# A change to a kernel

A Trainium2 kernel in raw Bass. Each change is traced through the code before it is run; then its result is given, and at the end why.

## The inputs

From the reference program:

~~~python
D_MODEL = 1024
BATCH = 1
SEQ = 256
DEPTH = 2
HEAD_DIM = 64
N_HEAD_SLOTS = D_MODEL // HEAD_DIM
MIX_WIDTH = N_HEAD_SLOTS * HEAD_DIM
HEADS_PER_MIXER = N_HEAD_SLOTS // 2
KV_HEADS = 2
GROUP = HEADS_PER_MIXER // KV_HEADS
HQ = HEADS_PER_MIXER * HEAD_DIM
KVW = KV_HEADS * HEAD_DIM
Q_BLOCK = 128
NSA_CMP_LEN = 32
NSA_CMP_STRIDE = 16
NSA_SEL_LEN = 64
NSA_SEL_TOP = 8
NSA_WINDOW = 512
NSA_FORCE = 1e4
SWA_WINDOW = 128
MOBA_BLOCK = 256
MOBA_TOP = 3
MOBA_Q_CHUNK = 32
REL_BUCKETS = 32
REL_MAX_DIST = 128
D_FF = ((8 * D_MODEL // 3 + 255) // 256) * 256
RMS_EPS = 1e-6
NEG = -1e30
AB_WIDTH = HQ + 6 * KVW + 3 * HEADS_PER_MIXER + HQ + 2 * KVW
CD_WIDTH = HQ + 2 * KVW + 3 * HQ
N_EVEN = (DEPTH + 1) // 2
N_ODD = DEPTH // 2
DEPTH_2 = 1
MIX_WIDTH_2 = D_MODEL
D_CONV = MIX_WIDTH_2 // 2
D_SSM = MIX_WIDTH_2 - D_CONV
CONV_HEAD_DIM = 64
CONV_HEADS = D_CONV // CONV_HEAD_DIM
CONV_WIDTH = 3
SSM_GROUP_CH = 16
SSM_GROUPS = D_SSM // SSM_GROUP_CH
SSM_STATE = 64
N_MOD = 9
def setup_inputs(seed=0):
    out = dict(first_inputs(seed))
    for name, value in second_inputs(seed + 1).items():
        if name != "x":
            out[name + "_2"] = value
    return out
def setup_inputs(seed=0):
    import zlib
    import numpy as np
    out = dict(_drawn_inputs(seed))
    spreads = {}
    factors = {'swa_sinks': 8.0,
     'b_mod_2': 3.171,
     'ffn1_norm_2': 8.0,
     'mix_norm_2': 3.829,
     'lambda_re_2': 64.0,
     'lambda_im_2': 29.6,
     'log_dt_2': 40.12,
     'ssm_b_re_2': 42.832,
     'ssm_b_im_2': 39.384,
     'ssm_c_re_2': 44.232,
     'ssm_c_im_2': 34.904,
     'glu_b_2': 56.613,
     'out_norm_conv_2': 35.513,
     'out_norm_ssm_2': 32.341,
     'ffn2_norm_2': 8.0}
    for name, (base, spread) in spreads.items():
        noise = np.random.default_rng([zlib.crc32(name.encode()), seed]).standard_normal(out[name].shape)
        drawn = base * np.exp(spread * noise) if base else spread * noise
        out[name] = __import__('jax').numpy.asarray(drawn.astype(out[name].dtype))
    for name, factor in factors.items():
        out[name] = (out[name] * factor).astype(out[name].dtype)
    return out
~~~

## The kernel

This version passes the check below. Parts that the changes do not touch are left out, as marked.

~~~python
import math
from contextlib import ExitStack
import numpy as np
import concourse.bass as bass
from concourse import mybir
NEG = -1e30
RAW, HL, AHEAD = 5, 6, 4
COLS, HALF = 2048, 1024
WORK0, NWORK = 4, 4
LNEXP = "natural_log_exp_and_others"
def small_items():
    return [("mb", 168), ("nw", 64), ("f1n", 8), ("mxn", 8), ("f2n", 8), ("fin", 8),
# ... lines 13 to 29 left out
    def ffn(tag):
        out = []
        for j in range(22):
            out.append(("w", (tag, "in", j)))
            if j >= 2 and j % 2 == 0:
                out.append(("w", (tag, "dn", (j - 2) // 2)))
        return out + [("w", (tag, "dn", 10))]
# ... lines 37 to 59 left out
    def up(self, *events, by=1):
        self.n += by
        for ev in events:
            self.value[ev] = self.n
        return self.sem, by
    def at(self, event):
        return self.sem, self.value.get(event, 1) if Tally.counting else self.value[event]
    def now(self):
        return self.sem, self.n
# ... lines 69 to 74 left out
    def wait_ge(self, sem, v):
        if v > self.met.get(id(sem), 0):
            self.met[id(sem)] = v
            self.e.wait_ge(sem, v)
class Banks:
# ... lines 80 to 83 left out
        self.idle, self.bank, self.before, self.holder = list(range(self.n)), {}, {}, {}
    def take(self, key):
        i = self.idle.pop(0)
        self.bank[key], self.before[key], self.holder[i] = i, self.holder.get(i), key
        return i
    def give(self, key):
        self.idle.append(self.bank[key])
# ... lines 91 to 128 left out
        for _ in range(n):
# ... lines 130 to 135 left out
def build(nc, xT, small, vecs, ssm, consts, firsts, WS, scratch, out):
# ... lines 137 to 139 left out
    O = mybir.AluOpType
    F = mybir.ActivationFunctionType
# ... lines 142 to 150 left out
    with ctx:
        def sb(name, shape, dt=fp32):
            return ctx.enter_context(nc.sbuf_tensor(name, shape, dt))
        def tally(name):
            return Tally(nc, ctx, name)
        PS = ctx.enter_context(nc.psum_tensor("PS", [128, 8, 512], fp32))
# ... lines 157 to 162 left out
        TMP = sb("TMP", [128, 8, 256])
        SQ = sb("SQ", [128, 8, 256])
        HH = sb("HH", [128, 8, 256], f32r)
        HLo = sb("HLo", [128, 8, 256], f32r)
# ... lines 167 to 170 left out
        means2 = sb("means2", [128, 128])
        MV = sb("MV", [128, 168])
        AV = sb("AV", [128, 8])
        GV = sb("GV", [128, 8])
# ... lines 175 to 184 stand in the diff
        P, A, D, G = tally("pe_done"), tally("act_done"), tally("dve_done"), tally("pool_done")
        IN = [tally(f"chunk{i}") for i in range(RAW)]
        SMALL, XIN, FIRST, CONST = tally("small_in"), tally("x_in"), tally("first_in"), tally("const_in")
        CIN, C2IN = tally("c_in"), tally("cond_in")
# ... lines 189 to 194 stand in the diff
        def C(n):
            o, w = co[n]
            return CN[:, o:o + w]
        def FI(n):
            return SC[:, 10752 + fo[n][0]:10752 + fo[n][0] + fo[n][1]]
        def bank(key):
            return PS[:, WORK0 + banks.bank[key], :]
        def acc_tile(n):
            return PS[:, n // 2, (n % 2) * 256:(n % 2) * 256 + 256]
# ... lines 204 to 209 left out
        def flat(a):
            return a.rearrange("p a b -> p (a b)")
# ... lines 212 to 218 left out
        FMT = SC[:, 0:3328].rearrange("p (t n) -> p t n", t=13)
# ... lines 220 to 222 left out
        DUP = SC[:, 11904:12928].rearrange("p (s g n) -> p s g n", s=2, g=2)
        sqf = flat(SQ[:, :, :])
# ... lines 225 to 230 left out
        ge = sqf[0:24, 1400:1656]
# ... lines 232 to 235 left out
        H2 = [(HH[:, k, :], HLo[:, k, :]) for k in range(8)]
# ... lines 237 to 250 left out
        stick_flat = [(SC[:, 11904:12672], SC[:, 6656:7424], SC[:, 7424:8192]),
                      (sqf[:, 0:768], sqf[:, 768:1536], flat(TMP[:, 0:3, :]))]
        stick_cube = [[x.rearrange("p (h n) -> p h n", h=2) for x in f] for f in stick_flat]
        Wv = [WVT[:, i, :] for i in range(22)]
        rr = Wv[20]
# ... lines 256 to 280 stand in the diff
            idle = [0]
            opened = set()
            def mm(o, l, r, start, stop):
                return e.matmul(o, l, r, start=start, stop=stop, skip_group_check=True)
            def freed(key):
                return D.at(("free", key)) if ("free", key) in D.value else A.at(("free", key))
            def take(key):
                i = banks.take(key)
                last = banks.before[key]
                if last is not None and last[0] != "idle":
                    w.wait_ge(*freed(last))
                return PS[:, WORK0 + i, :]
# ... lines 293 to 299 left out
            def busy(n):
                idle[0] += 1
                key = ("idle", idle[0])
                ps = take(key)
                w.wait_ge(*G.at("zeros"))
                for i in range(2 * n):
                    mm(ps[:, 0:256], zb[:, 0:128], zb, True, True)
                banks.give(key)
# ... lines 308 to 316 left out
            def mm3(o, wt, src, k, start, stop, tag):
                w.wait_ge(*A.at(("hh", tag, k)))
                mm(o, wt[0], src[0], start, False)
# ... lines 320 to 327 stand in the diff
                        wt = [x.rearrange("p (t k n) -> p t k n", t=nt // 2, k=kt) for x in weight(key, half)]
                        for k in range(kt):
                            i = mm3(ps[:, h * 256:(h + 1) * 256], [x[:, t, k, :] for x in wt], src[k], k,
                                    h == 0 and k == 0, k == kt - 1, tag)
                        evs = [used(key, half)] if nt == 2 or h == 1 else []
                        i.then_inc(*P.up(("lin", key, pr), *evs))
                    banks.give((key, pr))
            def linear_tm(o, key, half, ks, wt, start, stop):
# ... lines 336 to 342 left out
                i.then_inc(*P.up(("lin", key, half), used(key, half)))
# ... lines 344 to 367 left out
            def total(ps, k, n, tag, first, last):
                w.wait_ge(*(G if ("total", tag, k) in G.value else D).at(("total", tag, k)))
                x = mm(ps[:, 0:256], means[:, :] if n == 1024 else means2[:, :], SQ[:, k, :], first, last)
                if last:
                    x.then_inc(*P.up(("sum", tag)))
# ... lines 373 to 395 left out
            def ffn(tag, slow):
# ... lines 397 to 409 left out
                for j in range(22):
# ... lines 411 to 413 left out
                    if j == 0:
                        wt.append([x.rearrange("p (k n) -> p k n", k=8) for x in weight(key, 1)])
                        turns = [(g, k) for k in range(8) for g in range(2)]
# ... lines 417 to 598 left out
            def stick_scores(g):
                for i in range(2):
                    hs = slice(i * 64, i * 64 + 64)
                    q, kk = FMT[hs, 4 + g, :], FMT[hs, 8 + g, :]
# ... lines 603 to 629 left out
            drain("cd", CD)
            linear_out("cdo")
# ... lines 632 to 692 stand in the diff
                for k in ks:
# ... lines 694 to 700 stand in the diff
            for k in (0, 2):
# ... lines 702 to 710 stand in the diff
            add_gated("end", 160)
            banks.give(("xs", "end"))
        def act(e):
            w = Waits(e)
            walk = Walk(plan, units, where, order)
            def fn(o, a, f, **k):
                return e.activation(o, a, f, **k)
            def high(us):
                for j, h in us:
                    if plan[j][0] == "w":
# ... lines 721 to 724 left out
                        fn(HI[:, s % HL, :], raw_half(j, h), F.Copy).then_inc(*A.up(("hi", s)))
            def use(key, half):
                high(walk.weight(key, half))
                walk.done(key, half)
# ... lines 729 to 746 left out
            def evacuate(key, dst, ev):
                w.wait_ge(*P.at(("lin", key, 0)))
                fn(dst, bank((key, 0)), F.Copy).then_inc(*A.up(("free", (key, 0)), ev))
# ... lines 750 to 763 left out
            def squares(tag, src, ready, n=8, SQ=SQ):
                for k in range(n):
                    w.wait_ge(*ready(k))
                    fn(SQ[:, k, :], src(k), F.Square).then_inc(*A.up(("sq", tag, k)))
# ... lines 768 to 780 left out
            def ffn(tag, slow):
# ... lines 782 to 923 left out
            def stick_scores(g):
                zf, af, lf = stick_flat[g % 2]
# ... lines 926 to 931 left out
            def stick_sums(g):
                zf, af, lf = stick_flat[g % 2]
# ... lines 934 to 949 left out
            add_normed("f1", "cdo", 64)
            w.wait_ge(*C2IN.at("cond"))
            fn(CB[:, :], CB[:, :], F.Silu).then_inc(*A.up("cact"))
# ... lines 953 to 971 stand in the diff
                evacuate(("in2", n), flat(U[:, 2 * n:2 * n + 2, :]), "u" if n else "u0")
            for n in range(6):
# ... lines 974 to 993 stand in the diff
                for h in range(2):
                    j = 2 * pr + h
# ... lines 996 to 1002 stand in the diff
            for j in range(4):
                w.wait_ge(*D.at(("yn", j)))
# ... lines 1005 to 1011 stand in the diff
            modulate("f3", 144, 152)
            ffn("f3", lambda j: None)
            add_gated("end", 160)
            root("end", 0)
        def dve(e):
# ... lines 1017 to 1037 left out
            def use(key, half):
                low(walk.weight(key, half))
                walk.done(key, half)
# ... lines 1041 to 1045 left out
                e.scalar_tensor_tensor(q, ps[:, 0:256], 1e-6, r, O.add, O.mult).then_inc(*D.up(("free", ("xs", tag))))
# ... lines 1047 to 1074 left out
            def total(tag, k, SQ=SQ):
                w.wait_ge(*A.at(("sq", tag, k + 1)))
                e.tensor_tensor(SQ[:, k, :], SQ[:, k, :], SQ[:, k + 1, :], O.add).then_inc(*D.up(("total", tag, k)))
# ... lines 1078 to 1198 left out
            def cmp_windows(s):
                w.wait_ge(*DUPED.at("in"))
                for hp in range(2):
                    rows = slice(hp * 64, hp * 64 + 64)
                    src = DUP[rows, s, 0, :]
# ... lines 1204 to 1210 left out
                e.scalar_tensor_tensor(s3, bank(("cs", qt))[:, 0:8 * nk].rearrange("p (h k) -> p h k", h=8), 0.125,
                                       BI[:, 0:8, bo:bo + 16 * (nk - 1) + 1:16], O.mult, O.add) \
# ... lines 1213 to 1251 left out
            def ts(o, a, x, y, f, g=None, ev=()):
                w.wait_ge(*D.now())
                if g is None:
                    e.tensor_scalar(o, a, x, None, f).then_inc(*D.up(*ev))
                else:
                    e.tensor_scalar(o, a, x, y, f, g).then_inc(*D.up(*ev))
# ... lines 1258 to 1260 left out
            def tt(o, a, b, f, ev=()):
                w.wait_ge(*D.now())
                e.tensor_tensor(o, a, b, f).then_inc(*D.up(*ev))
            def exp_exact(o, x):
# ... lines 1265 to 1276 left out
                w.wait_ge(*D.now())
                yield e.tensor_scalar(kint[:, :], kint[:, :], 23, None, O.logical_shift_left).then_inc(*D.up())
                yield tt(o, x3, kint[:, :].bitcast(fp32), O.mult)
            def rates():
# ... lines 1281 to 1288 left out
                yield ts(r_, th, 3.1415925, -3.1415925, O.min, O.max, ev=["angle"])
                w.wait_ge(*A.at("abs"))
                yield ts(c1, c1, -0.5, math.pi / 2, O.mult, O.add, ev=["cosarg"])
                yield tt(cs, s1, s1, O.mult)
# ... lines 1293 to 1301 stand in the diff
                w.wait_ge(*D.now())
                yield e.reciprocal(d1, d1).then_inc(*D.up())
                yield tt(qr, nr, S("lre"), O.mult)
                yield tt(d2, ni, S("lim"), O.mult)
# ... lines 1306 to 1325 left out
            def stick_sums(g):
                (zf, af, lf), zm = stick_flat[g % 2], stick_cube[g % 2][0]
                w.wait_ge(*A.at(("sl", g)))
                e.scalar_tensor_tensor(lf, zf, 0.0, af, O.max, O.add).then_inc(*D.up(("sf", g)))
                for i in range(2):
                    w.wait_ge(*P.at(("sc", g, i)))
                    e.tensor_tensor(zm[:, i, :], zm[:, i, :], bank(("sc", g, i))[:, 0:384], O.add) \
                        .then_inc(*D.up(("free", ("sc", g, i)), ("sz", g, i)))
# ... lines 1334 to 1342 left out
            for i in range(4):
                out_parts("cdo", i)
# ... lines 1345 to 1457 stand in the diff
            r = root("ssmy", 1)
            for j in range(4):
                e.scalar_tensor_tensor(Y[:, j, :], Y[:, j, :], S("ons")[:, j:j + 1], r, O.mult, O.mult) \
# ... lines 1461 to 1467 stand in the diff
            modulate("f3", 144, 152, S("f2n"))
            ffn("f3", iter(()))
# ... lines 1470 to 1474 left out
        def pool(e):
            w = Waits(e)
            def totals(tag):
                for k in (0, 2):
                    w.wait_ge(*A.at(("sq", tag, k + 1)))
                    e.tensor_tensor(SQ[:, k, :], SQ[:, k, :], SQ[:, k + 1, :], O.add) \
                        .then_inc(*G.up(("total", tag, k)))
# ... lines 1482 to 1488 left out
            def skewed(hh):
                skh = bass.AP(scratch.tensor, hh * 8 * 384, [[1, 128], [384, 8], [1, 256]])
                e.dma_start(BR.rearrange("p (h n) -> p h n", h=8), skh).then_inc(*SKEW.up(hh, by=16))
            e.memset(zeros[:, :], 0.0).then_inc(*G.up("zeros"))
            e.memset(means[:, :], 1.0 / 1024).then_inc(*G.up())
            e.memset(means2[:, :], 1.0 / 512).then_inc(*G.up())
            e.memset(eps[:, 0:1], 1e-6).then_inc(*G.up())
            e.memset(nones[:, :], -1.0).then_inc(*G.up("consts"))
            for q in range(2):
                w.wait_ge(*A.at(("free", ("tab", q))))
                e.dma_start(scratch[8 * q:8 * q + 8, :], vbs[q]).then_inc(*TABOUT.up(q, by=16))
# ... lines 1500 to 1504 left out
            add_normed("cd")
            w.wait_ge(*D.at(("col", 95)))
# ... lines 1507 to 1518 stand in the diff
                return e.tensor_tensor(o, a, b, f).then_inc(*G.up(*ev))
            def double(n):
                g3 = G0[:, 0:16 * n].rearrange("p (i t) -> p i t", i=16)
                prb, pib = [q.unsqueeze(2).to_broadcast([128, 16, n]) for q in (pr, pi)]
# ... lines 1523 to 1528 left out
            def square(x, y, o, p):
                tt(a1, x, x, O.mult)
                tt(a2, y, y, O.mult)
                tt(p, x, y, O.mult)
# ... lines 1533 to 1579 stand in the diff
            w = Waits(e)
            e.dma_start(CB[:, :], vecs[0:1, :].to_broadcast([128, 1024])).then_inc(*CIN.up("c", by=16))
            e.dma_start(SM[:, :], small).then_inc(*SMALL.up("in", by=16))
            for j, p in enumerate(plan):
                if j >= RAW:
                    kind, key = plan[j - RAW]
                    if kind == "mod":
                        w.wait_ge(*D.at(("col", 2 * key + 1)))
# ... lines 1588 to 1591 left out
                e.dma_start(rawt[:, j % RAW, :], WS[j]).then_inc(*IN[j % RAW].up(j, by=16))
            w.wait_ge(*D.at("result"))
            e.dma_start(out, TMP[:, :, :]).then_inc(*OUT.up("all", by=16))
# ... lines 1595 to 1606 left out
        def _(e):
            pe(e)
        @block.scalar
        def _(e):
            act(e)
        @block.vector
        def _(e):
            dve(e)
        @block.gpsimd
        def _(e):
            pool(e)
        @block.sync
        def _(e):
# ... lines 1620 to 1648 left out
def kernel(**inputs):
# ... lines 1650 to 1653 left out
    def col(v):
# ... lines 1655 to 1680 left out
    for j, (kind, key) in enumerate(plan):
# ... lines 1682 to 1685 left out
        elif key[0] in ("ab", "cd", "in2"):
# ... lines 1687 to 1689 left out
        elif key[0] in ("abo", "cdo", "o2"):
# ... lines 1691 to 1747 left out
~~~

## The check

Each version is built for the chip and then run in the instruction-level simulator with its race detector on. The run must end, and the outputs must be finite and agree with the reference within bounds. A version can fail by a data race, a semaphore race, a deadlock, NaN or inf, wrong values, a read of memory that it has not written, or a refusal by the build. The simulator fills memory that was never written with NaN and refuses most reads of bytes that still belong to an earlier tile.

## Change 1, to the kernel above

~~~diff
--- before.py
+++ after.py
@@ -175,10 +175,9 @@
         CB = sb("CB", [128, 1024])
         WVT = sb("WVT", [128, 22, 16])
         RS = sb("RS", [128, 4, 256])
-        HF = sb("HF", [128, 2, 256])
         HDH = sb("HDH", [128, 3, 256], f32r)
         HDL = sb("HDL", [128, 3, 256], f32r)
-        SIL = sb("SIL", [128, 2, 256])
+        FB = sb("FB", [128, 1024])
         SC = sb("SC", [128, 13312])
         eps = sb("eps", [128, 2])
         kint = sb("kint", [128, 16], i32)
@@ -189,6 +188,7 @@
         TABOUT, SKEW, DUPED, SSMIN, OUT = (tally("tab_out"), tally("skewed"), tally("doubled"), tally("ssm_in"),
                                            tally("out_done"))
         banks = Banks(NWORK)
+        HF, SIL = [FB[:, o:o + 512].rearrange("p (a n) -> p a n", a=2) for o in (0, 512)]
         def S(n):
             o, w = so[n]
             return SM[:, o:o + w]
@@ -256,25 +256,28 @@
         dt_, th, n_, r_, s1, c1, cs, sn = Wv[0:8]
         x1, x2, x3 = Wv[8:11]
         nr, ni, d1, d2, qr, qi = Wv[10:16]
-        turns = {32: Wv[0:2], 64: Wv[2:4], 128: Wv[4:6]}
-        TB = SC[:, 0:8192].rearrange("p (i c t) -> p i c t", i=16, c=2)
+        turn32, rho = Wv[0:2], Wv[2]
+        ar, ai = Wv[21], ni
+        tmpf = flat(TMP[:, :, :])
+        def states(x):
+            return x.rearrange("p (c i n) -> p c i n", c=2, i=16)
+        TB = SC[:, 0:2048].rearrange("p (i c t) -> p i c t", i=16, c=2)
         TR, TI = TB[:, :, 0, :], TB[:, :, 1, :]
-        BT = SC[:, 8192:9216].rearrange("p (c u s) -> p c u s", c=2, u=4)
-        CRE, CIM = SC[:, 9216:9728], SC[:, 9728:10240]
-        BB = SC[:, 10240:11264].rearrange("p (c n) -> p c n", c=2)
-        B2 = SC[:, 11264:11776]
-        BRI = SC[:, 11776:12800]
-        G0 = SC[:, 10240:12288]
-        U = SC[:, 10240:11264].rearrange("p (t n) -> p t n", t=4)
-        Z = SC[:, 11264:12288].rearrange("p (t n) -> p t n", t=4)
-        GE = SC[:, 12288:13312].rearrange("p (t n) -> p t n", t=4)
+        RA = SC[:, 2048:3072].rearrange("p (i t) -> p i t", i=16)
+        G0 = SC[:, 2048:2560]
+        CRAW = states(SC[:, 2048:3072])
+        BT = SC[:, 3072:7168].rearrange("p (c l u s) -> p c l u s", c=2, l=4, u=4)
+        CL = SC[:, 7168:11264].rearrange("p (c i l n) -> p c i l n", c=2, i=16, l=4)
+        KT = SC[:, 11264:13312].rearrange("p (u l n) -> p u l n", u=4, l=4)
+        BRAW = SC[:, 12288:13312]
+        BBF = [SC[:, 11264:12288], sqf[:, 0:1024], sqf[:, 1024:2048], sqf[:, 0:1024]]
+        BB = [states(x) for x in BBF]
+        U = FB.rearrange("p (t n) -> p t n", t=4)
+        Z = PS[:, 2:4, :].rearrange("p b (t n) -> p (b t) n", t=2)
+        GE = SQ[:, 4:8, :]
         CY, Y = TMP[:, 0:4, :], TMP[:, 4:8, :]
-        CNEG = flat(HF[:, :, :])
-        def v_slot(i):
-            return [sqf[:, (i % 2) * 1024 + q * 256:(i % 2) * 1024 + (q + 1) * 256] for q in range(4)]
-        def x_slot(i):
-            x = flat(Y) if i % 2 == 0 else flat(GE)
-            return [x[:, q * 256:(q + 1) * 256] for q in range(4)]
+        HS = [x.rearrange("p (c i t) -> p c i t", c=2, i=4)
+              for x in (tmpf[:, 1024:1536], tmpf[:, 1536:2048], sqf[:, 1536:2048], flat(RS[:, 0:2, :]))]
         def pe(e):
             w = Waits(e)
             walk = Walk(plan, units, where, order)
@@ -320,8 +323,8 @@
                 mm(o, wt[1], src[0], False, False)
                 w.wait_ge(*D.at(("hlo", tag, k)))
                 return mm(o, wt[0], src[1], False, stop)
-            def linear_fm(key, src, tag, kt, nt):
-                for pr in range(nt // 2):
+            def linear_fm(key, src, tag, kt, nt, prs=None):
+                for pr in prs or range(nt // 2):
                     ps = take((key, pr))
                     for h in range(2):
                         half, t = (2 * pr + h) * 2 // nt, (2 * pr + h) % (nt // 2)
@@ -632,61 +635,78 @@
             add_normed("f1", 64)
             modulate("f1", 80)
             def turn(j):
-                if j in (2, 3):
-                    ps = take(("turn", j - 2))
-                    w.wait_ge(*G.at("bb"))
+                if j in (5, 6, 9, 10, 13, 14, 17, 18):
+                    n, c = (j - 5) // 4, (j - 5) % 4
+                    ps = take(("turn", n, c))
+                    w.wait_ge(*D.at(("bb", n)))
                     for u in range(4):
-                        x = e.transpose(ps[:, u * 128:(u + 1) * 128], BB[:, j - 2, u * 128:(u + 1) * 128], C("ident"))
-                    x.then_inc(*P.up(("turn", j - 2)))
-                    banks.give(("turn", j - 2))
+                        x = e.transpose(ps[:, u * 128:(u + 1) * 128],
+                                        BBF[n][:, c * 512 + u * 128:c * 512 + (u + 1) * 128], C("ident"))
+                    x.then_inc(*P.up(("turn", n, c)))
+                    banks.give(("turn", n, c))
+            def lags(j):
+                if j == 11:
+                    ps = take("kk")
+                    w.wait_ge(*D.at(("cl", 2)))
+                    for i in range(16):
+                        o = ps[32 * (i % 4):32 * (i % 4) + 32, i // 4 * 96:i // 4 * 96 + 96]
+                        for c in range(2):
+                            x = mm(o, BB[0][:, c, i, :], CL[:, c, i, 0:3, :], i < 4 and c == 0, c == 1)
+                    x.then_inc(*P.up("kk"))
+                    banks.give("kk")
             ffn("f1", turn)
             add_normed("f2", 88)
             modulate("f2", 104)
-            ffn("f2", lambda j: None)
+            ffn("f2", lags)
             add_gated("in2", 112)
             modulate("in2", 128)
-            def drive(i):
-                ut, rows = i // 4, slice(32 * (i % 4), 32 * (i % 4) + 32)
-                ps = take(("drive", i))
+            def drive(b):
+                ps = take(("drive", b)).rearrange("p (u c t) -> p u c t", u=4, c=2)
+                rows = slice(32 * b, 32 * b + 32)
                 w.wait_ge(*A.at("u"))
-                mm(ps[:, 0:256], BT[rows, 0, ut, :], U[rows, ut, :], True, True)
-                mm(ps[:, 256:512], BT[rows, 1, ut, :], U[rows, ut, :], False, True).then_inc(*P.up(("drive", i)))
-                banks.give(("drive", i))
-            def emit(i):
-                ut, rows, col = i // 4, slice(32 * (i % 4), 32 * (i % 4) + 32), slice(i * 32, i * 32 + 32)
-                oo = PS[rows, ut // 2, (ut % 2) * 256:(ut % 2) * 256 + 256]
-                xs = x_slot(i)
-                w.wait_ge(*G.at(("xp", i)))
-                w.wait_ge(*D.at(("xd", i)))
-                w.wait_ge(*SSMIN.at("c"))
-                mm(oo, CRE[:, col], xs[0], ut % 2 == 0, False)
-                mm(oo, CRE[:, col], xs[1], False, False)
-                mm(oo, CNEG[:, col], xs[3], False, False)
-                mm(oo, CIM[:, col], xs[2], False, True).then_inc(*P.up(("emit", i)))
-            def wave(n):
-                for i in (2 * n - 4, 2 * n - 3):
-                    if 0 <= i < 16:
-                        emit(i)
-                for i in (2 * n, 2 * n + 1):
-                    if i < 16:
-                        drive(i)
-            for n in range(2):
+                for u in range(4):
+                    for c in range(2):
+                        for n in range(4):
+                            t = U[rows, u, 4 - n:253 - n:4] if n else U[rows, u, 0:256:4]
+                            x = mm(ps[:, u, c, min(n, 1):64], BT[rows, c, n, u, :], t, u == 0 and c == 0 and n == 0, n == 3)
+                x.then_inc(*P.up(("drive", b)))
+                banks.give(("drive", b))
+            def near(u):
+                o4, u4 = [x.rearrange("p (m j) -> p m j", j=4) for x in (acc_tile(u), U[:, u, :])]
+                w.wait_ge(*D.at("kt"))
+                w.wait_ge(*A.at("u" if u > 1 else "u0"))
+                mm(o4[:, :, 1:4], KT[:, u, 0, :], u4[:, :, 1:4], u % 2 == 0, False)
+                mm(o4[:, :, 0:1], KT[:, u, 3, :], u4[:, :, 0:1], False, False)
+                mm(o4[:, :, 2:4], KT[:, u, 1, :], u4[:, :, 1:3], False, False)
+                mm(o4[:, :, 3:4], KT[:, u, 2, :], u4[:, :, 1:2], False, False)
+            def emit(b):
+                w.wait_ge(*D.at(("h", b)))
+                for u in range(4):
+                    for n in range(4):
+                        for c in range(2):
+                            k = u % 2 * 256 + n
+                            x = mm(PS[32 * b:32 * b + 32, u // 2, k:k + 253:4], CL[:, c, 4 * u + b, n, :],
+                                   HS[b][:, c, u, :], False, c == 1)
+                x.then_inc(*P.up(("emit", b)))
+            for n in range(8):
                 linear_fm(("in2", n), H2, "in2", 8, 2)
-            wave(0)
-            for n in range(6):
-                linear_fm(("in2", 2 + n), H2, "in2", 8, 2)
-                wave(n + 1)
+                if n in (1, 2):
+                    near(2 * n - 2)
+                    near(2 * n - 1)
+                    drive(2 * n - 2)
+                    drive(2 * n - 1)
+                if n in (4, 5):
+                    emit(n - 4)
+                if n in (5, 6):
+                    emit(n - 3)
+            linear_fm(("glu", 0), H2[4:8], "glu", 4, 4, [0])
             ps = take(("xs", "conv"))
-            wave(7)
             for k in (0, 2):
                 w.wait_ge(*D.at(("total", "conv", k)))
-                x = mm(ps[:, 0:256], means2[:, :], Z[:, k, :], k == 0, k == 2)
+                x = mm(ps[:, 0:256], means2[:, :], SQ[:, k, :], k == 0, k == 2)
             x.then_inc(*P.up(("sum", "conv")))
             banks.give(("xs", "conv"))
-            wave(8)
-            wave(9)
-            busy(12)
-            linear_fm(("glu", 0), H2[4:8], "glu", 4, 4)
+            linear_fm(("glu", 0), H2[4:8], "glu", 4, 4, [1])
             def out2(n, ks):
                 key = ("o2", n // 2)
                 wt = [x.rearrange("p (k n) -> p k n", k=8) for x in split(key, n % 2)]
@@ -694,7 +714,7 @@
                     i = mm3(acc_tile(n), [x[:, k, :] for x in wt], H2[k], k, n % 2 == 0 and k == 0, k == 7, "o2")
                 if ks[-1] == 7:
                     i.then_inc(*P.up(("acc", "o2", n), used(key, n % 2)))
-            for n in range(4):
+            for n in range(6):
                 weight(("o2", n // 2), n % 2)
                 out2(n, range(4))
             ps = take(("xs", "ssmy"))
@@ -702,9 +722,9 @@
                 total(ps, k, 512, "ssmy", k == 0, k == 2)
             banks.give(("xs", "ssmy"))
             for n in range(8):
-                if n > 3:
+                if n > 5:
                     weight(("o2", n // 2), n % 2)
-                out2(n, range(4, 8) if n < 4 else range(8))
+                out2(n, range(4, 8) if n < 6 else range(8))
             add_gated("f3", 136)
             modulate("f3", 152)
             ffn("f3", lambda j: None)
@@ -953,19 +973,29 @@
             e.preload_act_table_set(LNEXP)
             modulate("f1", 72, 80)
             def turn(j):
-                if j in (2, 3):
-                    w.wait_ge(*P.at(("turn", j - 2)))
-                    fn(BT[:, j - 2].rearrange("p u s -> p (u s)"), bank(("turn", j - 2)), F.Copy) \
-                        .then_inc(*A.up(("free", ("turn", j - 2))))
+                if j in (5, 6, 9, 10, 13, 14, 17, 18):
+                    n, c = (j - 5) // 4, (j - 5) % 4
+                    w.wait_ge(*P.at(("turn", n, c)))
+                    fn(BT[:, c, n].rearrange("p u s -> p (u s)"), bank(("turn", n, c)), F.Copy) \
+                        .then_inc(*A.up(("free", ("turn", n, c)), "bt"))
+            def lags(j):
+                if j == 0:
+                    w.wait_ge(*SSMIN.at("c"))
+                    fn(CL[:, 0, :, 0, :], CRAW[:, 0], F.Copy).then_inc(*A.up())
+                    fn(CL[:, 1, :, 0, :], CRAW[:, 1], F.Copy, scale=-1.0).then_inc(*A.up("c0"))
+                if j == 12:
+                    w.wait_ge(*P.at("kk"))
+                    w.wait_ge(*G.at("kt0"))
+                    for b in range(4):
+                        rows = slice(32 * b, 32 * b + 32)
+                        fn(KT[rows, :, 0:3, rows], bank("kk")[rows, 0:384].rearrange("p (u l n) -> p u l n", u=4, l=3),
+                           F.Copy).then_inc(*A.up(("free", "kk"), "kk"))
             ffn("f1", turn)
             add_normed("f2", "f1", 88)
             modulate("f2", 96, 104)
-            ffn("f2", lambda j: None)
+            ffn("f2", lags)
             add_gated("in2", 112)
             modulate("in2", 120, 128)
-            w.wait_ge(*SSMIN.at("c"))
-            fn(CNEG, CIM, F.Copy, scale=-1.0).then_inc(*A.up("cneg"))
-            w.wait_ge(*D.at("tables"))
             for n in range(2):
                 use(("in2", n), 0)
                 use(("in2", n), 1)
@@ -974,20 +1004,21 @@
                 use(("in2", 2 + n), 0)
                 use(("in2", 2 + n), 1)
                 if n < 2:
-                    evacuate(("in2", 2 + n), flat(Z[:, 2 * n:2 * n + 2, :]), ("c", n))
-            squares("conv", lambda j: CY[:, j, :], lambda j: D.at("conv"), n=4, SQ=Z)
+                    evacuate(("in2", 2 + n), flat(CY[:, 2 * n:2 * n + 2, :]), ("c", n))
+            e.preload_act_table_set("gelu_apprx_tanh_and_others")
+            w.wait_ge(*P.at(("emit", 3)))
+            for j in range(4):
+                fn(GE[:, j, :], acc_tile(j), F.Gelu_apprx_tanh).then_inc(*A.up(("ge", j)))
+            for j in range(4):
+                w.wait_ge(*A.at(("ge", j)))
+                fn(HH[:, 4 + j, :], GE[:, j, :], F.Copy).then_inc(*A.up(("hh", "glu", j)))
+            e.preload_act_table_set(LNEXP)
+            squares("conv", lambda j: CY[:, j, :], lambda j: D.at("conv"), n=4)
             root("conv", 0)
+            e.preload_act_table_set("sigmoid_and_others")
             for j in (0, 2):
                 w.wait_ge(*D.at(("cy", j + 1)))
                 parts("o2", j, CY[:, j:j + 2, :])
-            e.preload_act_table_set("gelu_apprx_tanh_and_others")
-            for j in range(4):
-                w.wait_ge(*D.at(("y", j)))
-                fn(GE[:, j, :], Y[:, j, :], F.Gelu_apprx_tanh).then_inc(*A.up(("ge", j)))
-            for j in range(4):
-                w.wait_ge(*A.at(("ge", j)))
-                fn(HH[:, 4 + j, :], GE[:, j, :], F.Copy).then_inc(*A.up(("hh", "glu", j)))
-            e.preload_act_table_set("sigmoid_and_others")
             for pr in range(2):
                 use(("glu", 0), pr)
                 w.wait_ge(*P.at(("lin", ("glu", 0), pr)))
@@ -996,7 +1027,7 @@
                     fn(Y[:, j, :], bank((("glu", 0), pr))[:, h * 256:(h + 1) * 256], F.Sigmoid,
                        bias=S("glub")[:, j:j + 1]).then_inc(*A.up(("sig", j), ("free", (("glu", 0), pr))))
             e.preload_act_table_set(LNEXP)
-            for n in range(4):
+            for n in range(6):
                 high(walk.weight(("o2", n // 2), n % 2))
             squares("ssmy", lambda j: Y[:, j, :], lambda j: D.at(("gl", j)), n=4)
             root("ssmy", 1)
@@ -1005,7 +1036,7 @@
                 w.wait_ge(*P.at(("lin", ("glu", 0), 1)))
                 parts("o2", 4 + j, Y[:, j:j + 1, :], n=1)
             for n in range(8):
-                if n > 3:
+                if n > 5:
                     high(walk.weight(("o2", n // 2), n % 2))
                 walk.done(("o2", n // 2), n % 2)
             add_gated("f3", 136)
@@ -1293,9 +1324,11 @@
                 yield ts(cs, cs, -2.0, 1.0, O.mult, O.add)
                 w.wait_ge(*A.at("cos"))
                 yield stt(sn, s1, 2.0, c1, O.mult, O.mult)
-                yield tt(nr, rr, cs, O.mult)
-                yield ts(nr, nr, 1.0, None, O.subtract)
+                yield tt(ar, rr, cs, O.mult)
+                yield ts(nr, ar, 1.0, None, O.subtract)
                 yield tt(ni, rr, sn, O.mult)
+                yield tt(rho, rr, rr, O.mult)
+                yield tt(rho, rho, rho, O.mult, ev=["rho"])
                 yield tt(d1, S("lre"), S("lre"), O.mult)
                 yield tt(d2, S("lim"), S("lim"), O.mult)
                 yield tt(d1, d1, d2, O.add)
@@ -1345,113 +1378,124 @@
             linear_out("cdo")
             add_normed("f1", 64, S("nw")[:, 40:48])
             modulate("f1", 72, 80, S("nw")[:, 48:56])
-            def powers():
-                for _ in range(20):
-                    yield
+            def times(o, x, qr, qi, turn, ev):
+                t1, t2 = [states(tmpf[:, o:o + 1024]) for o in (0, 1024)]
+                qrb, qib = [q.unsqueeze(1).unsqueeze(3).to_broadcast([128, 2, 16, 32]) for q in (qr, qi)]
+                yield tt(t1, x, qrb, O.mult)
+                yield tt(t2, x, qib, O.mult)
+                yield tt(o[:, 0], t1[:, 0], t2[:, 1], O.subtract if turn > 0 else O.add)
+                yield tt(o[:, 1], t1[:, 1], t2[:, 0], O.add if turn > 0 else O.subtract, ev=ev)
+            def inputs():
+                w.wait_ge(*SSMIN.at("b"))
+                yield from times(BB[0], states(BRAW), qr, qi, 1, [("bb", 0)])
+                for n in (1, 2, 3):
+                    if n == 3:
+                        w.wait_ge(*P.at(("turn", 1, 1)))
+                    yield from times(BB[n], BB[n - 1], ar, ai, 1, [("bb", n)])
                 w.wait_ge(*G.at(("powers", 32)))
                 w.wait_ge(*G.at("turns"))
-                for n in (32, 64, 128):
-                    m = min(16, 1024 // n)
-                    for i in range(0, 16, m):
-                        g3 = G0[:, 0:m * n].rearrange("p (i t) -> p i t", i=m)
-                        prb, pib = [q[:, i:i + m].unsqueeze(2).to_broadcast([128, m, n]) for q in turns[n]]
-                        tr, ti = TR[:, i:i + m, :], TI[:, i:i + m, :]
-                        yield tt(tr[:, :, n:2 * n], tr[:, :, 0:n], prb, O.mult)
-                        yield tt(g3, ti[:, :, 0:n], pib, O.mult)
-                        yield tt(tr[:, :, n:2 * n], tr[:, :, n:2 * n], g3, O.subtract)
-                        yield tt(ti[:, :, n:2 * n], ti[:, :, 0:n], prb, O.mult)
-                        yield tt(g3, tr[:, :, 0:n], pib, O.mult)
-                        yield tt(ti[:, :, n:2 * n], ti[:, :, n:2 * n], g3, O.add, ev=["tables"])
-            ffn("f1", powers(), 2)
+                g3 = G0.rearrange("p (i t) -> p i t", i=16)
+                prb, pib = [q.unsqueeze(2).to_broadcast([128, 16, 32]) for q in turn32]
+                yield tt(TR[:, :, 32:64], TR[:, :, 0:32], prb, O.mult)
+                yield tt(g3, TI[:, :, 0:32], pib, O.mult)
+                yield tt(TR[:, :, 32:64], TR[:, :, 32:64], g3, O.subtract)
+                yield tt(TI[:, :, 32:64], TI[:, :, 0:32], prb, O.mult)
+                yield tt(g3, TR[:, :, 0:32], pib, O.mult)
+                yield tt(TI[:, :, 32:64], TI[:, :, 32:64], g3, O.add, ev=["tables"])
+            def outputs():
+                yield
+                w.wait_ge(*A.at("c0"))
+                for n in (1, 2, 3):
+                    yield from times(CL[:, :, :, n, :], CL[:, :, :, n - 1, :], ar, ai, -1, [("cl", n)])
+                yield
+                yield
+                w.wait_ge(*A.at("kk"))
+                for u in range(4):
+                    yield e.tensor_scalar(KT[:, u, 3, :], C("ident"), S("ssmd")[:, u:u + 1], None, O.mult) \
+                        .then_inc(*D.up())
+                yield tt(KT[:, :, 0, :], KT[:, :, 0, :], KT[:, :, 3, :], O.add, ev=["kt"])
+            ffn("f1", inputs(), 1)
             add_normed("f2", 88, S("nw")[:, 56:64])
             modulate("f2", 96, 104, S("f1n"))
-            ffn("f2", iter(()))
+            ffn("f2", outputs(), 1)
             add_gated("in2", "f2", 112, 0.5)
             modulate("in2", 120, 128, S("mxn"))
             cv = S("conv").rearrange("p (k t) -> p k t", k=3)
-            def drive(i):
-                ps, m = bank(("drive", i)), v_slot(i)
-                both = sqf[:, (i % 2) * 1024:(i % 2) * 1024 + 512]
-                w.wait_ge(*P.at(("drive", i)))
-                w.wait_ge(*D.at("tables"))
-                if i > 1:
-                    w.wait_ge(*G.at(("xp", i - 2)))
-                    w.wait_ge(*D.at(("xd", i - 2)))
-                e.tensor_tensor(both, ps, TB[:, i].rearrange("p c t -> p (c t)"), O.mult).then_inc(*D.up())
-                e.tensor_tensor(m[2], ps[:, 256:512], TR[:, i, :], O.mult).then_inc(*D.up())
-                e.tensor_tensor(m[3], ps[:, 0:256], TI[:, i, :], O.mult) \
-                    .then_inc(*D.up(("v", i), ("free", ("drive", i))))
-            def scan(i):
-                m, xs = v_slot(i), x_slot(i)
-                ra = rr[:, i:i + 1].to_broadcast([128, 256])
-                w.wait_ge(*G.at(("v", i)))
-                e.tensor_tensor_scan(m[1], ra, m[0], 0.0, O.mult, O.add).then_inc(*D.up())
-                e.tensor_tensor_scan(m[3], ra, m[2], 0.0, O.mult, O.add).then_inc(*D.up(("scan", i)))
-                w.wait_ge(*D.now())
-                if i > 1:
-                    w.wait_ge(*P.at(("emit", i - 2)))
-                e.tensor_tensor(xs[0], TR[:, i, :], m[1], O.mult).then_inc(*D.up())
-                e.tensor_tensor(xs[3], TI[:, i, :], m[1], O.mult).then_inc(*D.up(("xd", i)))
-            def wave(n):
-                for i in (2 * n - 2, 2 * n - 1):
-                    if 0 <= i < 16:
-                        scan(i)
-                for i in (2 * n, 2 * n + 1):
-                    if i < 16:
-                        drive(i)
-            for n in range(2):
+            def scan(b4):
+                ps, t = bank(("drive", b4)).rearrange("p (i c t) -> p i c t", i=4, c=2), TB[:, b4:16:4]
+                af, bf, vf = sqf[:, 0:512], sqf[:, 512:1024], sqf[:, 1024:1536]
+                a, b = [x.rearrange("p (i c t) -> p i c t", i=4, c=2) for x in (af, bf)]
+                g, v = [x.rearrange("p (c i t) -> p c i t", c=2, i=4) for x in (af, vf)]
+                ra = RA[:, 4 * b4:4 * b4 + 4, :].rearrange("p i t -> p (i t)")
+                h = HS[b4]
+                w.wait_ge(*P.at(("drive", b4)))
+                w.wait_ge(*D.now())
+                e.tensor_tensor(a, ps, t, O.mult).then_inc(*D.up())
+                e.tensor_tensor(b[:, :, 0, :], ps[:, :, 0, :], t[:, :, 1, :], O.mult).then_inc(*D.up())
+                e.tensor_tensor(b[:, :, 1, :], ps[:, :, 1, :], t[:, :, 0, :], O.mult) \
+                    .then_inc(*D.up(("free", ("drive", b4))))
+                w.wait_ge(*D.now())
+                e.tensor_tensor(v[:, 0], a[:, :, 0, :], a[:, :, 1, :], O.add).then_inc(*D.up())
+                e.tensor_tensor(v[:, 1], b[:, :, 0, :], b[:, :, 1, :], O.subtract).then_inc(*D.up())
+                w.wait_ge(*D.now())
+                w.wait_ge(*G.at("ra"))
+                for c in range(2):
+                    e.tensor_tensor_scan(af[:, c * 256:c * 256 + 256], ra, vf[:, c * 256:c * 256 + 256], 0.0,
+                                         O.mult, O.add).then_inc(*D.up())
+                w.wait_ge(*D.now())
+                for c in range(2):
+                    e.tensor_tensor(b[:, :, c, :], t[:, :, c, :], g[:, c], O.mult).then_inc(*D.up())
+                    e.tensor_tensor(v[:, c], t[:, :, 1 - c, :], g[:, c], O.mult).then_inc(*D.up())
+                w.wait_ge(*D.now())
+                e.tensor_tensor(h[:, 0], b[:, :, 0, :], b[:, :, 1, :], O.add).then_inc(*D.up())
+                e.tensor_tensor(h[:, 1], v[:, 0], v[:, 1], O.subtract).then_inc(*D.up(("h", b4)))
+            def conv(c, key):
+                z, x = [flat(y[:, 2 * c:2 * c + 2, :]) for y in (Z, CY)]
+                w.wait_ge(*P.at(("lin", key, 0)))
+                w.wait_ge(*A.at(("c", c)))
+                e.tensor_tensor(z, x, bank((key, 0)), O.mult).then_inc(*D.up(("free", (key, 0))))
+                w.wait_ge(*D.now())
+                for j in (2 * c, 2 * c + 1):
+                    e.tensor_scalar(CY[:, j, :], Z[:, j, :], cv[:, 2, j:j + 1], None, O.mult).then_inc(*D.up())
+                    w.wait_ge(*D.now())
+                    e.scalar_tensor_tensor(CY[:, j, 1:256], Z[:, j, 0:255], cv[:, 1, j:j + 1], CY[:, j, 1:256],
+                                           O.mult, O.add).then_inc(*D.up())
+                    w.wait_ge(*D.now())
+                    e.scalar_tensor_tensor(CY[:, j, 2:256], Z[:, j, 0:254], cv[:, 0, j:j + 1], CY[:, j, 2:256],
+                                           O.mult, O.add).then_inc(*D.up())
+            def gated(c, key):
+                y = flat(CY[:, 2 * c:2 * c + 2, :])
+                w.wait_ge(*P.at(("lin", key, 0)))
+                w.wait_ge(*D.now())
+                e.tensor_tensor(y, y, bank((key, 0)), O.mult).then_inc(*D.up("conv", ("free", (key, 0))))
+            for n in range(8):
                 use(("in2", n), 0)
                 use(("in2", n), 1)
-            wave(0)
-            for n in range(6):
-                key = ("in2", 2 + n)
-                use(key, 0)
-                use(key, 1)
-                c = n % 2
-                if n in (2, 3):
-                    z = flat(Z[:, 2 * c:2 * c + 2, :])
-                    w.wait_ge(*P.at(("lin", key, 0)))
-                    w.wait_ge(*A.at(("c", c)))
-                    e.tensor_tensor(z, z, bank((key, 0)), O.mult).then_inc(*D.up(("free", (key, 0))))
-                    w.wait_ge(*D.now())
-                    for j in (2 * c, 2 * c + 1):
-                        e.tensor_scalar(CY[:, j, :], Z[:, j, :], cv[:, 2, j:j + 1], None, O.mult).then_inc(*D.up())
-                        w.wait_ge(*D.now())
-                        e.scalar_tensor_tensor(CY[:, j, 1:256], Z[:, j, 0:255], cv[:, 1, j:j + 1], CY[:, j, 1:256],
-                                               O.mult, O.add).then_inc(*D.up())
-                        w.wait_ge(*D.now())
-                        e.scalar_tensor_tensor(CY[:, j, 2:256], Z[:, j, 0:254], cv[:, 0, j:j + 1], CY[:, j, 2:256],
-                                               O.mult, O.add).then_inc(*D.up())
+                if 0 < n < 5:
+                    scan(n - 1)
                 if n in (4, 5):
-                    y = flat(CY[:, 2 * c:2 * c + 2, :])
-                    w.wait_ge(*P.at(("lin", key, 0)))
-                    w.wait_ge(*D.now())
-                    e.tensor_tensor(y, y, bank((key, 0)), O.mult).then_inc(*D.up("conv", ("free", (key, 0))))
-                wave(n + 1)
-            wave(7)
-            total("conv", 0, Z)
-            total("conv", 2, Z)
+                    conv(n - 4, ("in2", n))
+                if n == 6:
+                    gated(0, ("in2", 6))
+            for j in range(4):
+                w.wait_ge(*A.at(("hh", "glu", j)))
+                e.tensor_tensor(HLo[:, 4 + j, :], GE[:, j, :], HH[:, 4 + j, :].bitcast(fp32), O.subtract) \
+                    .then_inc(*D.up(("hlo", "glu", j)))
+            gated(1, ("in2", 7))
+            total("conv", 0)
+            total("conv", 2)
             r = root("conv", 0)
-            wave(8)
             for j in range(4):
                 e.scalar_tensor_tensor(CY[:, j, :], CY[:, j, :], S("onc")[:, j:j + 1], r, O.mult, O.mult) \
                     .then_inc(*D.up(("cy", j)))
                 if j % 2:
                     parts("o2", j - 1, CY[:, j - 1:j + 1, :])
-            for j in range(4):
-                w.wait_ge(*P.at(("emit", 15)))
-                e.scalar_tensor_tensor(Y[:, j, :], U[:, j, :], S("ssmd")[:, j:j + 1], acc_tile(j), O.mult, O.add) \
-                    .then_inc(*D.up(("y", j)))
-            for j in range(4):
-                w.wait_ge(*A.at(("hh", "glu", j)))
-                e.tensor_tensor(HLo[:, 4 + j, :], GE[:, j, :], HH[:, 4 + j, :].bitcast(fp32), O.subtract) \
-                    .then_inc(*D.up(("hlo", "glu", j)))
             for pr in range(2):
                 use(("glu", 0), pr)
                 for j in (2 * pr, 2 * pr + 1):
                     w.wait_ge(*A.at(("sig", j)))
                     e.tensor_tensor(Y[:, j, :], Y[:, j, :], GE[:, j, :], O.mult).then_inc(*D.up(("gl", j)))
-            for n in range(4):
+            for n in range(6):
                 low(walk.weight(("o2", n // 2), n % 2))
             for k in (0, 2):
                 total("ssmy", k)
@@ -1461,7 +1505,7 @@
                     .then_inc(*D.up(("yn", j)))
                 parts("o2", 4 + j, Y[:, j:j + 1, :], n=1)
             for n in range(8):
-                if n > 3:
+                if n > 5:
                     low(walk.weight(("o2", n // 2), n % 2))
                 walk.done(("o2", n // 2), n % 2)
             add_gated("f3", "o2", 136, 1.0)
@@ -1507,12 +1551,7 @@
             e.dma_start(CB[:, :], vecs[1:2, :].to_broadcast([128, 1024])).then_inc(*C2IN.up("cond", by=16))
             add_normed("f1")
             w.wait_ge(*D.at(("x", "f1", 7)))
-            e.dma_start(SC[:, 9216:10240], ssm[:, 1024:2048]).then_inc(*SSMIN.up("c", by=16))
-            e.dma_start(BRI, ssm[:, 0:1024]).then_inc(*SSMIN.up("b", by=16))
-            br, bi = [BRI[:, c * 512:c * 512 + 512].rearrange("p (i n) -> p i n", i=16) for c in range(2)]
-            bb = [BB[:, c, :].rearrange("p (i n) -> p i n", i=16) for c in range(2)]
-            b2 = B2.rearrange("p (i n) -> p i n", i=16)
-            qrb, qib = [q.unsqueeze(2).to_broadcast([128, 16, 32]) for q in (qr, qi)]
+            e.dma_start(BRAW, ssm[:, 0:1024]).then_inc(*SSMIN.up("b", by=16))
             pr, pi, a1, a2 = Wv[16:20]
             def tt(o, a, b, f, ev=()):
                 w.wait_ge(*G.now())
@@ -1533,47 +1572,29 @@
                 w.wait_ge(*G.now())
                 e.tensor_scalar(p, p, 2.0, None, O.mult).then_inc(*G.up())
                 tt(o, a1, a2, O.subtract, ev=["turns"])
-            w.wait_ge(*SSMIN.at("b"))
             w.wait_ge(*D.at("rates"))
-            tt(bb[0], br, qrb, O.mult)
-            tt(b2, bi, qib, O.mult)
-            tt(BB[:, 0, :], BB[:, 0, :], B2, O.subtract)
-            tt(bb[1], bi, qrb, O.mult)
-            tt(b2, br, qib, O.mult)
-            tt(BB[:, 1, :], BB[:, 1, :], B2, O.add, ev=["bb"])
+            w.wait_ge(*D.at(("hlo", "f1", 7)))
             e.memset(TR[:, :, 0:1], 1.0).then_inc(*G.up())
             e.memset(TI[:, :, 0:1], 0.0).then_inc(*G.up())
             e.tensor_copy(pr, cs).then_inc(*G.up())
             e.tensor_copy(pi, sn).then_inc(*G.up())
-            w.wait_ge(*P.at(("turn", 1)))
+            square(pr, pi, pr, pi)
+            square(pr, pi, pr, pi)
             for n in (1, 2, 4, 8, 16):
                 double(n)
-                square(pr, pi, *(turns[32] if n == 16 else (pr, pi)))
-            square(*turns[32], *turns[64])
-            square(*turns[64], *turns[128])
+                square(pr, pi, *(turn32 if n == 16 else (pr, pi)))
+            w.wait_ge(*D.at("tables"))
+            e.dma_start(SC[:, 2048:3072], ssm[:, 1024:2048]).then_inc(*SSMIN.up("c", by=16))
             add_normed("f2")
+            w.wait_ge(*A.at("c0"))
+            w.wait_ge(*D.at("rho"))
+            for b in range(4):
+                e.tensor_copy(RA[:, 4 * b:4 * b + 4, :], rho[:, b:16:4].unsqueeze(2).to_broadcast([128, 4, 64]))                     .then_inc(*G.up())
+            w.wait_ge(*G.now())
+            e.memset(RA[:, :, 0:1], 0.0).then_inc(*G.up("ra"))
+            w.wait_ge(*P.at("kk"))
+            e.memset(KT, 0.0).then_inc(*G.up("kt0"))
             add_gated("in2")
-            def drive(i):
-                m = v_slot(i)
-                w.wait_ge(*D.at(("v", i)))
-                e.tensor_tensor(m[0], m[0], m[1], O.add).then_inc(*G.up())
-                e.tensor_tensor(m[2], m[3], m[2], O.subtract).then_inc(*G.up(("v", i)))
-            def scan(i):
-                m, xs = v_slot(i), x_slot(i)
-                w.wait_ge(*D.at(("scan", i)))
-                if i > 1:
-                    w.wait_ge(*P.at(("emit", i - 2)))
-                e.tensor_tensor(xs[1], TI[:, i, :], m[3], O.mult).then_inc(*G.up())
-                e.tensor_tensor(xs[2], TR[:, i, :], m[3], O.mult).then_inc(*G.up(("xp", i)))
-            def wave(n):
-                for i in (2 * n - 2, 2 * n - 1):
-                    if 0 <= i < 16:
-                        scan(i)
-                for i in (2 * n, 2 * n + 1):
-                    if i < 16:
-                        drive(i)
-            for n in range(9):
-                wave(n)
             add_gated("f3")
             add_gated("end")
         def sp(e):
~~~

### Trace

1. Hunks in order.
- Buffers: HF and SIL become views of FB[128,1024].
- Views: the SSM tables in SC shrink to 64 steps. BT, CL, KT, RA, CRAW and BRAW are placed in SC, BB in SC and SQ, U on FB, Z on PSUM banks 2 and 3, GE on SQ[4:8], and HS on TMP, SQ and RS.
- PE: `linear_fm` takes `prs`; `turn` uses eight slots; `lags`, `near`, `drive(b)` and `emit(b)` replace the sixteen-wave form; the glu linear is split around the conv sum; out2 starts six tiles early.
- ACT: eight BT copies, the CL and KT copies, CY evacuation, and gelu moved before the conv squares.
- DVE: `ar`, `rho`, `inputs`, `outputs`, the new `scan`, `conv` and `gated`, with HLo for glu written before `gated(1)`.
- Pool: turns cut to 32, then the `c` load, RA, and the KT memset. The waves are gone.

2. FB replaces two 512-element buffers with one of 1024 elements, so SBUF does not grow. SC indices: TB 0:2048, RA 2048:3072, BT 3072:7168, CL 7168:11264, KT 11264:13312. The total is 13312, exactly the width of SC. BRAW 12288:13312 and BBF[0] 11264:12288 lie under KT. KT is cleared only after `w.wait_ge(*P.at("kk"))`, and that lag product is the last reader of BB[0] among the printed lines.

3. Is the four-step split right? `drive` sums lags 0 to 3 into the chunk-start state, so output 4m needs C·h + D·u. Output 4m+1 adds K0·u(4m+1). Output 4m+2 adds K0 and K1, and output 4m+3 adds K0, K1 and K2. `near` does this with slots 1:4, 2:4 and 3:4, and KT slot 3 (the D diagonal) serves column 0. D is also added into slot 0 by `tt(KT[:, :, 0, :], ...)`. The arithmetic agrees.

4. PSUM bits: near(0) starts bank 0, and near(1) has start False on disjoint columns whose bits are clear, so it overwrites. near(2) does the same for bank 1. emit(b) uses start False on columns that near has written in every quadrant, so it accumulates. u=1, n=3 gives columns 259:512:4, which is 64 columns inside the bank.

5. Z in banks 2 and 3: DVE writes fp32, and each later instruction has one PSUM tensor input, which is legal. out2(4) writes bank 2 after `hh` of o2, which ACT derives from CY after DVE's `cy` events, later than the last read of Z. That order closes.

6. Work banks, taken from the idle list in order, with relative numbers: in2 0→0, in2 1→1, drives 0,1→2,3, in2 2→0, drives 2,3→1,2, in2 3→3, in2 4→0, in2 5→1, in2 6→2, in2 7→3. in2 3 needs drive 1 freed, which is `scan(1)` at DVE trip 2. in2 5 needs scan(2) at trip 3, and in2 6 needs scan(3) at trip 4. No printed wait runs backwards.

7. Does PE wait for glu weights that ACT splits too late? PE runs glu pr 0 before the conv sum, while ACT's `use(("glu", 0), 0)` follows `root("conv", 0)`. Splitting runs ahead (`AHEAD` is 4), and glu half 0 is one unit after in2 7 half 1. The body of Walk is left out, but this distance fits. Six o2 halves held at once exactly fill `HL` = 6; whether Walk allows that rests on the same omitted lines.

8. Scratch: scan uses sqf 0:1536 and HS[2] is sqf 1536:2048, which overlaps GE (1024:2048). ACT writes GE after `w.wait_ge(*P.at(("emit", 3)))`. emit(3) waits for h(3), and all earlier emits precede it on PE, where matmuls complete in program order. GE is ordered.

9. Next, the HH rows that gelu feeds: `fn(HH[:, 4 + j, :], GE[:, j, :], F.Copy)`. H2 is `(HH[:, k, :], HLo[:, k, :])` for k in 0..7, and `linear_fm(("in2", n), H2, "in2", 8, 2)` reads all eight for every n from 0 to 7. What holds the write behind the last read?
PE trips: n=4 is in2 4, emit 0. n=5 is in2 5, emit 1, emit 2. n=6 is in2 6, emit 3. n=7 is in2 7 alone. So emit(3)'s increment comes before in2 7 is issued, and satisfying that wait says nothing of in2 7's reads of HH[4:8].

10. Is there another wait on ACT that covers in2 7? ACT's loop ends with use(in2 7, 0) and use(in2 7, 1). It evacuates only in2 0 to in2 3, since the other evacuation is under `if n < 2`. After the loop come the emit wait, the gelus, `w.wait_ge(*A.at(("ge", j)))` and the HH copies. None names P lin of in2 7.
Could a high-slot wait cover it indirectly? From in2 7 half 1 as unit 0, four ahead is o2's second half, unit 4. With six slots its predecessor is unit -2, in2 6 half 1. Reusing in2 7 half 1's slot needs unit 6, beyond the lookahead. That does not close it.

11. DVE has the same gap. `e.tensor_tensor(HLo[:, 4 + j, :], GE[:, j, :], ...)` waits for `hh glu j`, then writes HLo[4:8]. The wait on P lin of in2 7 comes only in `gated(1, ("in2", 7))`, placed after these writes. The preceding gated(0) waits for in2 6 only.
The removed code had ACT wait on `y`, which DVE produced after `P.at(("emit", 15))`, issued in wave(9) after every in2 linear. That order went with the moved emit.

12. Timing: in2 7 has 2 × 8 × 3 matmuls of 256 columns. ACT needs a table load and four gelus after emit(3), so the overwrite can fall inside in2 7. Even if it lands late, nothing orders the accesses.

13. Remaining places. SSMIN's second load is issued after D `tables`, which follows DVE's wait for the first, so its count is unambiguous. RA is written after c0 and D `tables`, when CRAW and G0 are dead. HS[0] and HS[1] lie on Y's half of TMP; `scan` writes them after P drive, by which time the in2 parts that PE consumed are finished. ACT's CY evacuations wait for P lin of in2 2 and 3, after all hlo of in2. Whether `times` in ffn f1 may already overwrite TMP depends on omitted ffn lines.

14. Weighing: the slot lookahead is plausible but unseen, while the HH[4:8] and HLo[4:8] overwrite against in2 7's matmul reads has no ordering edge on any schedule. The forecast is that the race detector reports a write-after-read between ACT's glu copy (or DVE's low part) and PE's in2 7, before any output is compared.

Verdict before the run: it fails with a data race (chance of passing: 6 in 100).

### Result

The version failed with a data race.

~~~text
RaceCondition: Single-core race (core 0)
WRITE(HH) without proper synchronization with prior op READ(HH) which is PE instruction #7362, but this WRITE is only synchronized with PE instructions through #7348.
Prior Instruction I-7889 :  PE Matmult out=[dt.float32@PS_set+2560:[[4096, 128], [1, 256]]] in=[dt.float32r@HH_set+1024:[[2048, 128], [1, 256]], dt.float32r@LO_set+4608:[[6144, 128], [1, 128]]] start_tensor_calc=False stop_tensor_calc=False tile_size=(128, 128) tile_position=(0, 0) 
Current Instruction I-11273 : ACT Activation wait:S[act_done]>=723 out=[dt.float32r@HH_set+1024:[[2048, 128], [1, 256]]] in=[dt.float32@SQ_set+1024:[[2048, 128], [1, 256]], 0, 1, 0] func=ActivationFunctionType.Copy  update:S[act_done]++1
~~~

## Trying a fix

Steps 9 to 11 found this: ACT's glu copy writes `HH` at 1024, row 4, synchronized with PE only through #7348, while #7362 still reads it. ACT must wait for the `lin` event of in2 7 before its copies; DVE's `HLo` writes inherit that through `hh glu`.

~~~diff
--- before.py
+++ after.py
@@ -1010,4 +1010,5 @@
             for j in range(4):
                 fn(GE[:, j, :], acc_tile(j), F.Gelu_apprx_tanh).then_inc(*A.up(("ge", j)))
+            w.wait_ge(*P.at(("lin", ("in2", 7), 0)))
             for j in range(4):
                 w.wait_ge(*A.at(("ge", j)))
~~~

The last matmul of in2 7 raises the awaited count, so every read of the old rows precedes both overwrites. No cycle shows: in2 7 takes the bank of in2 3, which ACT has already evacuated, and its weights are split before the wait. The remaining risk is a fault that the race hid, chiefly six o2 halves held in `HL` slots by the left-out Walk, or the glu split running late. A pass is the likelier outcome. Chance of passing: 78 in 100.

The patched version passed the check.

The run confirms that the one added wait removes the reported race and that no deadlock or further fault appears in the check. The patched version was not run on a chip. It cures the fault: DVE's `HLo` writes inherit the order through `hh glu`. It gives up the overlap of ACT's four glu copies with in2 7, while the gelus may still overlap. The forecast leaned on the left-out Walk for slots.

## Why change 1 failed

The deciding rule is the message's: a write by one engine needs a semaphore path from an earlier read of the same bytes by another. The Trainium skill's page "Trainium Architecture — The Big Picture" also calls unsynchronized access to the same memory by independent engines a real hazard. Before the change a path ran through `y`, which DVE raised after `P.at(("emit", 15))`, behind every in2 matmul. In the failing version a chip could feed gelu values into in2 7, depending on timing (not run).

The trace in hindsight. Step 9 decided it, and steps 10 and 11 closed the other routes. Step 12 has one false detail: it puts the table load after emit(3), but `e.preload_act_table_set("gelu_apprx_tanh_and_others")` stands before `w.wait_ge(*P.at(("emit", 3)))`, so only the gelus stand between that wait and the copy; the verdict does not rest on it. Step 1 calls the old form sixteen-wave; it ran sixteen drives and sixteen emits in ten waves, `wave(0)` to `wave(9)` on PE. The recount holds for the bank rotation in step 6, the 48 matmuls in step 12 and the SC ranges in step 2.

The second fault named, DVE's HLo[4:8] write ahead of `gated(1, ("in2", 7))`, keeps its place in the patched version. It waits for ACT's copies as before, and those copies now follow in2 7.

Steps 7 and 10 leaned on the left-out body of Walk, and step 13 left TMP open on left-out ffn lines. The patched version changes neither, so its pass settles both doubts for the check, not for the chip.

To carry over. When a change moves an overwrite, or makes it wait for another event or for one that now comes earlier in the reading engine's queue, list every read of those bytes issued after that event and look for another wait that covers it. Check the high and low halves separately, since different engines write them.
